# A change to a kernel

A Trainium2 kernel in Tile for eight cores. Each change is traced through the code before it is run; then its result is given, and at the end why.

## The inputs

From the reference program:

~~~python
D_MODEL = 1024
BATCH = 1
SEQ = 1024
DEPTH = 1
HEAD_DIM = 64
D_MIX = D_MODEL
DIFF_HEADS = (3 * D_MIX) // (8 * HEAD_DIM)
DIFF_DV = HEAD_DIM
DIFF_DK = HEAD_DIM // 2
DSA_HEADS = (3 * D_MIX) // (8 * HEAD_DIM)
DSA_DH = HEAD_DIM
DSA_LATENT = 2 * HEAD_DIM
N_IDX_HEADS = 8
D_IDX = 64
DSA_TOPK_MAX = 256
RET_HEADS = D_MIX // HEAD_DIM - DIFF_HEADS - DSA_HEADS
RET_DK = HEAD_DIM
RET_DV = HEAD_DIM
RET_CHUNK = 128
Q_BLOCK = 128
ROPE_BASE = 10000.0
NORM_EPS = 1e-6
NEG = -1e30
IDX_SCALE = (N_IDX_HEADS ** -0.5) * (D_IDX ** -0.5)
IN_SIZES = (
    DIFF_HEADS * 2 * DIFF_DK,
    DIFF_HEADS * 2 * DIFF_DK,
    DIFF_HEADS * DIFF_DV,
    DSA_HEADS * DSA_DH,
    DSA_LATENT,
    N_IDX_HEADS * D_IDX,
    D_IDX,
    N_IDX_HEADS,
    RET_HEADS * RET_DK,
    RET_HEADS * RET_DK,
    RET_HEADS * RET_DV,
    D_MIX,
)
IN_COLS = sum(IN_SIZES)
kernel_name = "hymba_style_diff_dsa_retention_trunk"
_drawn_inputs = setup_float32
def setup_float32(seed: int = 0) -> dict:
    key = jax.random.key(0)
    ks = jax.random.split(key, 11)
    f32 = jnp.float32
    x = jax.random.normal(ks[0], (BATCH, SEQ, D_MODEL), f32)
    attn_norm = 1.0 + 0.02 * jax.random.normal(ks[1], (DEPTH, D_MODEL), f32)
    w_in = jax.random.normal(ks[2], (DEPTH, D_MODEL, IN_COLS), f32) * D_MODEL ** -0.5
    diff_lambda = 0.1 * jax.random.normal(ks[3], (DEPTH, 4, DIFF_DK), f32)
    diff_norm = 1.0 + 0.02 * jax.random.normal(ks[4], (DEPTH, DIFF_DV), f32)
    kv_norm = 1.0 + 0.02 * jax.random.normal(ks[5], (DEPTH, DSA_LATENT), f32)
    w_uk = jax.random.normal(ks[6], (DEPTH, DSA_HEADS, DSA_DH, DSA_LATENT), f32) * DSA_LATENT ** -0.5
    w_uv = jax.random.normal(ks[7], (DEPTH, DSA_HEADS, DSA_LATENT, DSA_DH), f32) * DSA_LATENT ** -0.5
    ret_norm = 1.0 + 0.02 * jax.random.normal(ks[8], (DEPTH, RET_DV), f32)
    w_out = jax.random.normal(ks[9], (DEPTH, D_MIX, D_MODEL), f32) * (D_MIX ** -0.5) * (2 * DEPTH) ** -0.5
    final_norm = 1.0 + 0.02 * jax.random.normal(ks[10], (D_MODEL,), f32)
    return {"x": x, "attn_norm": attn_norm, "w_in": w_in, "diff_lambda": diff_lambda,
            "diff_norm": diff_norm, "kv_norm": kv_norm, "w_uk": w_uk, "w_uv": w_uv,
            "ret_norm": ret_norm, "w_out": w_out, "final_norm": final_norm}
def setup_float32(seed=0):
    import zlib
    import numpy as np
    out = dict(_drawn_inputs(seed))
    spreads = {}
    factors = {'attn_norm': 4.254,
     'diff_lambda': 3.831,
     'diff_norm': 8.0,
     'kv_norm': 8.0,
     'ret_norm': 8.0,
     'final_norm': 2.922}
    for name, (base, spread) in spreads.items():
        noise = np.random.default_rng([zlib.crc32(name.encode()), seed]).standard_normal(out[name].shape)
        drawn = base * np.exp(spread * noise) if base else spread * noise
        out[name] = __import__('jax').numpy.asarray(drawn.astype(out[name].dtype))
    for name, factor in factors.items():
        out[name] = (out[name] * factor).astype(out[name].dtype)
    return out
def setup_inputs():
    return {k: jnp.asarray(v).astype(jnp.bfloat16) for k, v in setup_float32(0).items()}
~~~

## The kernel

This version passes the check below. Parts that the changes do not touch are left out, as marked.

~~~python
import math
import ml_dtypes
import numpy as np
import concourse.bass as bass
from concourse import mybir
from concourse.libnrt import PhysicalAddress, get_dma_mask_from_physical, logical_to_physical_core_id
BF = mybir.dt.bfloat16
F32 = mybir.dt.float32
FH = mybir.dt.float16
A = mybir.AluOpType
AF = mybir.ActivationFunctionType
AX = mybir.AxisListType
NB = 16
C_DQ, C_DK, C_DV, C_SQ, C_CKV, C_IQ, C_IK, C_IW = 0, 384, 768, 1152, 1536, 1664, 2176, 2240
C_RQ, C_RK, C_RV, C_G, C_END = 2248, 2504, 2760, 3016, 4040
EPS = 1e-6
NEG = -1e30
def input_shard_spec():
    return {}
def tables():
    S = 1024
    t = np.arange(128)
# ... lines 23 to 44 left out
def kernel(tc, ins, outs):
    nc = tc.nc
    V, S, P, T = nc.vector, nc.scalar, nc.gpsimd, nc.tensor
    ALL = [list(range(8))]
# ... lines 49 to 52 left out
    iot_d = nc.inline_tensor(np.tile(np.arange(8, dtype=np.float32) * 1e30, (128, 1)).astype(np.float32), name="iot")
    import contextlib
    with contextlib.ExitStack() as es:
# ... lines 56 to 58 left out
        ET = mybir.EngineType
        def t_(shape, dt=F32, name=None, tag=None):
            return sb.tile(shape, dt, name=name, tag=tag or name)
        def mm(shape=(128, 512), dt=F32, name="mm"):
            return ps.tile(list(shape), dt, name=name, tag="mm", bufs=2)
        def acc(shape=(128, 512), dt=F32, name="acc"):
            return ps.tile(list(shape), dt, name=name, tag="acc", bufs=2)
        def s2():
            return ps.tile([128, 2, 512], F32, name="s2", tag="s2", bufs=2)
# ... lines 68 to 71 left out
        def wtile(name, c0, c1):
            return t_([128, 8, c1 - c0], BF, name)
        def wload(w, c0, c1, k0, k1):
            ld(out=w[:, k0:k1, :], in_=wv[:, k0:k1, c0:c1])
        def after(w, dep):
            V.tensor_copy(w, dep)
# ... lines 78 to 99 left out
        def bload(off, ap, n):
            ld(out=small[:, off:off + n], in_=ap.partition_broadcast(128))
# ... lines 102 to 111 left out
        wE = wtile("wE", C_SQ, C_CKV)
        wG = wtile("wG", C_G, C_END)
        wO = t_([128, 8, 1024], BF, "wO")
        wuk = t_([128, 3, 128], BF, "wuk")
        wuv = t_([128, 6, 64], BF, "wuv")
        onesb = t_([128, 128], BF, "onesb")
        V.memset(onesb[:], 1.0)
        warm = t_([128, 512], BF, "warm")
        V.memset(warm[:], 0.0)
        S.activation(warm[0:1, 0:1], onesb[0:1, 0:1], AF.Exp)
        wp = acc()
        for _ in range(11):
            T.matmul(wp[:], onesb[:], warm[:], start=True, stop=True)
        eighth = t_([128, 1], FH, "eighth")
        V.memset(eighth[:], 0.125)
# ... lines 127 to 146 left out
        NR = 8
# ... lines 148 to 154 left out
        V.tensor_copy(idb[:], idf[:])
        idh = t_([128, 128], FH, "idh")
        V.tensor_copy(idh[:], idf[:])
        def rstd(out, ssq, scale, n):
            P.tensor_scalar(out, ssq, scale, EPS, A.mult, A.add)
            P.tensor_tensor(out, out, mhalf[:, :n], A.pow)
        gt = mm((128, 8), BF, "gt")
        T.transpose(gt[:], gcol8[:], idb[0:8, 0:8])
        gcol = t_([128, 8], F32, "gcol")
        V.tensor_copy(gcol[:], gt[:])
        xt = mm((128, 8, 128), BF, "xt")
        for k in range(8):
            T.transpose(xt[:, k, :], x_sb[:, k * 128:(k + 1) * 128], idb[:])
        for _ in range(9):
            T.matmul(wp[:], onesb[:], warm[:], start=True, stop=True)
        junk = t_([128, 1024], BF, "junk")
        ssq = t_([128, 1], F32, "ssq")
# ... lines 172 to 182 left out
        for e in range(2):
            q = slice(4 * e, 4 * e + 4)
            V.tensor_tensor(xg[:, q], xt[:, q], gcol[:, q].unsqueeze(2).to_broadcast([128, 4, 128]), A.mult)
            S.copy(xh[:, q], xg[:, q])
        for e in range(2):
            q = slice(4 * e, 4 * e + 4)
            V.tensor_tensor(xl[:, q], xg[:, q], xh[:, q], A.subtract)
        iq_p = mm()
        ik_p = acc()
        def iproj(o, c0, c1, h, ks):
            for k in ks:
                T.matmul(o[:, :c1 - c0], (xh, xl)[h][:, k, :], wA[:, k, c0 - C_CKV:c1 - C_CKV],
                         start=(h == 0 and k == 0), stop=(h == 1 and k == 7))
        iproj(ik_p, C_IK, C_RQ, 0, range(8))
        iproj(iq_p, C_IQ, C_IK, 0, range(4))
        rb = acc()
        T.matmul(rb[:, :128], onesf[:], dg[:], start=True, stop=True)
        iproj(ik_p, C_IK, C_RQ, 1, range(8))
        iproj(iq_p, C_IQ, C_IK, 0, range(4, 8))
# ... lines 202 to 213 left out
        ik_mine = t_([128, 2, 128], BF, "ik_mine")
        S.copy(ik_mine[:], ikt[:])
        n1 = cc1.remote_dma_broadcast_einops(ik_all[:].rearrange("p r a t -> p r (a t)"), ik_mine[:].rearrange("p a t -> p (a t)"),
                                             remote_sem=cc1.sems[0], repeat="R p f -> S p R f")
# ... lines 218 to 232 left out
        iqv = iq_p[:].rearrange("p (h d) -> p h d", h=8)
        S.copy(iqs[:, :, 0, :], iqv)
        after(wD[0:1, 0, 0:1], iqs[0:1, 0, 0, 0:1])
        V.tensor_tensor(iqs[:, :, 1, :], iqv, iqs[:, :, 0, :], A.subtract)
        ck_p = mm()
        for k in range(8):
            T.matmul(ck_p[:, 0:128], uT[:, k, :], wA[:, k, 0:128], start=(k == 0), stop=(k == 7))
# ... lines 240 to 242 left out
        def dk_mm(cks):
            for c, k in cks:
                T.matmul(dk_p[0:96, c * 128:(c + 1) * 128], wB[:, k, c * 96:(c + 1) * 96], uT[:, k, :],
                         start=(k == 0), stop=(k == 7))
# ... lines 247 to 256 left out
        for g in range(2):
            S.copy(iqT[:, 4 * g:4 * g + 4], iqt[:, 4 * g:4 * g + 4])
        V.scalar_tensor_tensor(mV[:, 390:518], ck_p[:, 0:128], crs[:], small[:, 1088:1216], A.mult, A.mult)
        dk_mm(cks[20:])
        S.copy(mT[0:96, 0:4, :], dk_p[0:96, :].rearrange("p (c t) -> p c t", c=4))
        r2, r3 = cc2.sems
        n2_ = cc2.remote_dma_broadcast_einops(aT[:].rearrange("p r a t -> p r (a t)"), mT[:].rearrange("p a t -> p (a t)"),
# ... lines 264 to 268 left out
        def head(h):
# ... lines 270 to 273 left out
            else:
                sps = [mm()[:], mm()[:]]
            for g in range(2):
                T.matmul(sps[g], iqT[:, h, :], ik_all[:, g * 4:g * 4 + 4, 0, :], start=True, stop=False)
                T.matmul(sps[g], iqT[:, h, :], ik_all[:, g * 4:g * 4 + 4, 1, :], start=False, stop=True)
            rl = rls if h == 7 else wk.tile([128, 1024], F32, name="rl")
            if heads[0] % 3:
# ... lines 281 to 286 left out
            else:
                o = sums[h]
                V.scalar_tensor_tensor(o[:], rl[:], sg[:, h:h + 1], fc[:, 0:1024] if h == 0 else o[:], A.mult, A.add)
        def pafter(w, dep):
            P.tensor_copy(w, dep)
# ... lines 292 to 298 left out
        def dq_mm(cks):
            for c, k in cks:
                T.matmul(dq_p[0:96, c * 128:(c + 1) * 128], wD[:, k, c * 96:(c + 1) * 96], uT[:, k, :],
                         start=(k == 0), stop=(k == 7))
# ... lines 303 to 308 left out
        dq_mm(cks[20:])
        dv_p = mm()
        for k in range(8):
            T.matmul(dv_p[:, 0:384], uT[:, k, :], wV[:, k, :], start=(k == 0), stop=(k == 7))
# ... lines 313 to 315 left out
        def reorder(dst, src):
            P.tensor_copy(dst, src.rearrange("p r (j i) -> p j r i", j=8))
# ... lines 318 to 320 left out
        for a in range(3):
            S.mul(qD[a * 32:a * 32 + 32, :, a, :], dq_p[a * 32:a * 32 + 32, :].rearrange("p (c t) -> p c t", c=4), 32 ** -0.5)
        S.copy(mV[:, 0:390].rearrange("p (h e) -> p h e", h=6)[:, :, 0:64], dv_p[:, 0:384].rearrange("p (h e) -> p h e", h=6))
        n3_ = cc2.remote_dma_broadcast_einops(aV[:], mV[:], remote_sem=r3, repeat="R (j i) f -> S (R i) j f",
                                              sizes={"j": 8, "i": NB})
        cc2.wait_inc(r3, n3_, acquire=[aV[:]])
        c2.__exit__(None, None, None)
        aR = t_([128, 8, 2, 128], BF, "aR", "xg")
        aW = t_([128, 8, 256], FH, "aW")
        co3 = tc.collective(replica_groups=ALL, shared_outs=[aR[:], aW[:]], sems=2)
        cc3 = co3.__enter__()
        mx = t_([128, 1], F32, "mx")
        V.tensor_tensor_reduce(score[:], score[:], rls[:], 1.0, -1e37, A.add, A.max, mx[:])
        lo = t_([128, 1], F32, "lo")
        jf = junk
        jb = t_([128, 1024], BF, "jb", "xl")
        V.tensor_tensor_reduce(jf[:], score[:], cbp[:], 1.0, 1e30, A.add, A.min, lo[:])
        pafter(wG[0:1, 0, 0:1], mV[0:1, 0:1])
        pafter(wG[0:1, 0, 512:513], mV[0:1, 0:1])
        pafter(wE[0:1, 0, 0:1], mV[0:1, 0:1])
        for g in range(2):
            ld(out=wG[:, :, 512 * g:512 * g + 512], in_=wv[:, :, C_G + 512 * g:C_G + 512 * g + 512])
        wload(wE, C_SQ, C_CKV, 0, 8)
        ld(out=wuk[:], in_=ins["w_uk"][0].rearrange("(c p) d r -> (p d) c r", p=2))
        ld(out=wuv[:], in_=ins["w_uv"][0].rearrange("h r d -> r h d"))
        def kT(c, j, p1=128):
            if c == 4:
                return cT[:, j, :]
            k, c = (kA, c) if c < 3 else (kA3, 0) if c == 3 else (kR, c - 5)
            return k[0:p1, c, j].rearrange("p r i -> p (r i)")
# ... lines 351 to 355 left out
        P.tensor_single_scalar(nst[:], stp[:], -1.0, A.mult)
        cnt = t_([128, 1], F32, "cnt")
        an = t_([128, 1], F32, "an")
        n2 = t_([128, 1], F32, "n2")
        mm_ = t_([128, 1], F32, "mm_")
        base = t_([128, 2], F32, "base")
        t1 = t_([128, 1], F32, "t1")
        m3 = t_([128, 2], F32, "m3")
        V.tensor_single_scalar(m3[:, 0:1], mx[:], 2.0 / 3, A.mult)
        V.tensor_single_scalar(m3[:, 1:2], mx[:], 1.0 / 3, A.mult)
        V.scalar_tensor_tensor(n2[:], lo[:], -1.0 / 3, m3[:, 0:1], A.mult, A.subtract)
        V.scalar_tensor_tensor(t1[:], lo[:], 2.0 / 3, m3[:, 1:2], A.mult, A.add)
        def probes(r):
            S.activation(jf[:], score[:], AF.Sign, bias=n2[:], accum_out=an[:])
            V.tensor_scalar(jb[:], score[:], t1[:], None, A.is_ge, A.add, accum_out=cnt[:])
            V.scalar_tensor_tensor(base[:, 0:1], stp[:, r:r + 1], -2.0 / 3 if r < NR - 1 else -1.25, t1[:], A.mult, A.add)
            V.scalar_tensor_tensor(base[:, 1:2], stp[:, r:r + 1], 1.0 / 3 if r < NR - 1 else 1.25, t1[:], A.mult, A.subtract)
        def narrow(r):
            V.tensor_single_scalar(an[:], an[:], -512.0, A.is_ge)
            V.scalar_tensor_tensor(mm_[:], cnt[:], 256.0, an[:], A.is_ge, A.add)
            V.scalar_tensor_tensor(n2[:], mm_[:], nst[:, r:r + 1], base[:, 1:2], A.mult, A.add)
            V.scalar_tensor_tensor(t1[:], mm_[:], stp[:, r:r + 1], base[:, 0:1], A.mult, A.add)
        acd = t_([128, 12, 128], BF, "acd")
        def diff_scores(j, pr, p1):
            n = 128 - NB * j
            sp = s2()
            for b in range(2):
                c = 2 * pr + b
                T.matmul(sp[:, b, 0:3 * n], kT(c, j, p1), qD[0:p1, c, :, NB * j:128], start=True, stop=False)
                T.matmul(sp[:, b, 0:3 * n].rearrange("p (a t) -> p a t", a=3)[:, :, 0:NB], bc[:, 0:128],
                         id6[:, 0:3, NB * j:NB * j + NB], start=False, stop=True)
            return sp[:, :, 0:3 * n].rearrange("p b (a t) -> p b a t", a=3)
        def diff_max(j, pr, direct=False):
            sv = diff_scores(j, pr, 96)
            dst = acd[:, 6 * pr:6 * pr + 6, NB * j:128].rearrange("p (b a) t -> p b a t", b=2)
            if j == 0:
                S.copy(dst, sv)
            elif direct:
                todo.append((dst, sv))
            else:
                tv = wk.tile([128, 2, 3, 128 - NB * j], BF, name="tv", bufs=4)
                S.copy(tv[:], sv)
                todo.append((dst, tv[:]))
        todo = []
        def fold():
            dst, tv = todo.pop(0)
            V.tensor_tensor(dst, tv, dst, A.max)
        do = [None, None]
        def diff_exp(j, pr):
            pT = pTs[j % 4]
            if do[pr] is None:
                do[pr] = acc()
            sv = diff_scores(j, pr, 128)
            S.activation(pT[:, 6 * pr:6 * pr + 6, NB * j:128].rearrange("p (b a) t -> p b a t", b=2), sv, AF.Exp)
        def diff_pv(j, pr):
            pT = pTs[j % 4]
            for m in range(6):
                h = 3 * pr + m // 2
                T.matmul(do[pr][:, m * 65:(m + 1) * 65], pT[:, 6 * pr + m, :], aV[:, j, h * 65:h * 65 + 65],
                         start=(j == 7 and m == 0), stop=(j == 0), skip_group_check=True)
        rT = t_([128, 8, 4, 128], BF, "rT", "wC")
        rps = {}
        def ret_mm(j):
            n = 128 - NB * j
            if j:
                P.memset(rT[:, j, :, 0:NB * j], 0.0)
            rp = rps[j] = mm()
            for c in range(2):
                T.matmul(rp[:, c * 2 * n:(c + 1) * 2 * n], kT(5 + c, j), rqB[:, c, :, NB * j:128], start=True, stop=True)
        def ret_ev(j, dve):
            n = 128 - NB * j
            (V.tensor_copy if dve else S.copy)(rT[:, j, :, NB * j:128], rps[j][:, 0:4 * n].rearrange("p (h t) -> p h t", h=4))
            dgv = rT[:, j, :, NB * j:NB * j + NB]
            P.tensor_tensor(dgv, dgv, bc[:, 128:].unsqueeze(1).to_broadcast([128, 4, NB]), A.mult)
        sqT = t_([128, 3, 128], FH, "sqT")
        qlT = t_([128, 6, 128], FH, "qlT")
        cT = t_([128, 8, 128], FH, "cT", "iqs")
        gts = t_([128, 1024], F32, "gts")
        y = t_([128, 1024], FH, "y")
        yT = t_([128, 8, 128], FH, "yT", "iqT")
        gps = [None, None]
        def gate_mm(g, ks=range(8)):
            if ks[0] == 0:
                gps[g] = mm()
            for k in ks:
                T.matmul(gps[g][:], uT[:, k, :], wG[:, k, g * 512:(g + 1) * 512], start=(k == 0), stop=(k == 7))
        def gate_act(g):
            th_ = t_([128, 512], F32, f"th{g}", "jb2" if g else "cbp")
            gv = gts[:, g * 512:(g + 1) * 512]
            S.activation(th_[:], gps[g][:], AF.Tanh, scale=0.5)
            S.copy(gv, gps[g][:])
            P.tensor_tensor(th_[:], th_[:], gv, A.mult)
            P.tensor_tensor(gv, th_[:], gv, A.add)
        def head_norm(o, n, gate, dst, i):
            sq2 = t_([128, n, 64], F32, f"sq2{i}")
            ss = t_([128, n], F32, f"ss{i}")
            P.tensor_tensor(sq2[:], o, o, A.mult)
            def red():
                V.tensor_reduce(ss[:], sq2[:], AX.X, A.add)
            def fin():
                rstd(ss[:], ss[:], 1.0 / 64, n)
                P.tensor_tensor(sq2[:], o, gate, A.mult)
                P.tensor_tensor(dst, sq2[:], ss[:].unsqueeze(2).to_broadcast([128, n, 64]), A.mult)
            return red, fin
        nv = t_([128, 2, 64], F32, "nv")
        lv = small[:, 1280:1408].rearrange("p (a b d) -> p a b d", a=2, b=2)
        lp = t_([128, 2, 32], F32, "lp")
        ls = t_([128, 2], F32, "ls")
        nlam = t_([128, 1], F32, "nlam")
        P.tensor_single_scalar(nv[:, 0, :], small[:, 1024:1088], 0.5 * 0.8, A.mult)
        P.tensor_single_scalar(nv[:, 1, :], small[:, 1216:1280], 0.5, A.mult)
        P.tensor_tensor(lp[:], lv[:, :, 0], lv[:, :, 1], A.mult)
        rqk = t_([128, 8, 2, 32], F32, "rqk")
        cosT = fc[:, 1024:1280].rearrange("p (h d) -> p h d", h=8)
        sinT = fc[:, 1280:1536].rearrange("p (h d) -> p h d", h=8)
        ro = t_([128, 8, 2, 32], BF, "ro")
        rof = ro[:].rearrange("p h a d -> p (h a d)")
        ra = t_([128, 8, 32], F32, "ra")
        rb1 = t_([128, 8, 32], F32, "rb1")
        ra2 = t_([128, 8, 32], F32, "ra2")
        rb2 = t_([128, 8, 32], F32, "rb2")
        def rotate(q):
            P.tensor_tensor(ra[:, q], rqk[:, q, 0], cosT[:, q], A.mult)
            P.tensor_tensor(rb1[:, q], rqk[:, q, 1], sinT[:, q], A.mult)
            P.tensor_tensor(ro[:, q, 0], ra[:, q], rb1[:, q], A.subtract)
            P.tensor_tensor(ra2[:, q], rqk[:, q, 0], sinT[:, q], A.mult)
            P.tensor_tensor(rb2[:, q], rqk[:, q, 1], cosT[:, q], A.mult)
            P.tensor_tensor(ro[:, q, 1], ra2[:, q], rb2[:, q], A.add)
        sqp = [None]
        def sq_mm():
            sq_p = sqp[0] = mm()
            for c in range(3):
                for k in range(8):
                    T.matmul(sq_p[:, c * 128:(c + 1) * 128], wE[:, k, c * 128:(c + 1) * 128], uT[:, k, :],
                             start=(k == 0), stop=(k == 7))
        qlp = []
        def ql_mm():
            for g in range(2):
                ql_p = mm()
                qlp.append(ql_p)
                for m in range(3):
                    h = 2 * m + g
                    p0 = (h % 2) * 64
                    T.matmul(ql_p[:, m * 128:(m + 1) * 128], wuk[p0:p0 + 64, h // 2, :], sqT[p0:p0 + 64, h // 2, :],
                             start=True, stop=True)
        def ql_ev():
            for g in range(2):
                V.tensor_single_scalar(qlT[:, g:6:2, :], qlp[g][:, 0:384].rearrange("p (h t) -> p h t", h=3), 64 ** -0.5, A.mult)
        units = [(j, pr) for j in range(8) for pr in range(2)]
        pos = [0]
        def maxes(n, direct=False):
            for j, pr in units[pos[0]:pos[0] + n]:
                diff_max(j, pr, direct)
            pos[0] += n
        def folds(n):
            for _ in range(n):
                fold()
        eu = [(j, pr) for pr in range(2) for j in range(7, -1, -1)]
        epos = [0, 0]
        def exps(n):
            for _ in range(n):
                if epos[0] < 16:
                    diff_exp(*eu[epos[0]])
                    epos[0] += 1
                while epos[1] < epos[0] - 2:
                    diff_pv(*eu[epos[1]])
                    epos[1] += 1
        def pvs():
            while epos[1] < epos[0]:
                diff_pv(*eu[epos[1]])
                epos[1] += 1
        maxes(4)
        rqk_p = mm()
        for k in range(8):
            T.matmul(rqk_p[:], uT[:, k, :], wC[:, k, 0:512], start=(k == 0), stop=(k == 7))
        probes(0)
        maxes(2, True)
        S.copy(rqk[:], rqk_p[:].rearrange("p (h a d) -> p h a d", h=8, a=2))
        rotate(slice(4, 8))
        folds(4)
        maxes(2)
        rv_p = mm()
        for k in range(8):
            T.matmul(rv_p[:, 0:256], uT[:, k, :], wC[:, k, 512:768], start=(k == 0), stop=(k == 7))
        narrow(0)
        probes(1)
        S.copy(mW[:], rv_p[:, 0:256])
        maxes(2)
        folds(4)
        rt = mm((128, 2, 128), BF, "rt")
        for c in range(2):
            T.transpose(rt[:, c, :], rof[:, 256 + c * 128:384 + c * 128], idb[:])
        S.copy(mR[:], rt[:])
        maxes(2)
        r4, r5 = cc3.sems
        n4 = cc3.remote_dma_broadcast_einops(aR[:].rearrange("p r a t -> p r (a t)"), mR[:].rearrange("p a t -> p (a t)"),
                                             remote_sem=r4, repeat="R p f -> S p R f")
        n5 = cc3.remote_dma_broadcast_einops(aW[:], mW[:], remote_sem=r5, repeat="R (j i) f -> S (R i) j f",
                                             sizes={"j": 8, "i": NB})
        for g in range(2):
            pafter(wO[0:1, 4 * g, 0:1], mR[0:1, 0, 0:1])
            ld(out=wO[:, 4 * g:4 * g + 4, :], in_=wov[:, 4 * g:4 * g + 4, :])
        bload(0, ins["final_norm"][:], 1024)
        rotate(slice(0, 4))
        gate_mm(0)
        narrow(1)
        probes(2)
        maxes(4, True)
        folds(len(todo))
        gate_act(0)
        ct = mm((128, 8, 128), FH, "ct")
        for j in range(8):
            T.transpose(ct[:, j, :], aV[:, j, 390:518], idh[:])
        narrow(2)
        at = ps.tile([128, 12, 128], BF, name="at", tag="s2", bufs=2)
        for m in range(12):
            T.transpose(at[:, m, :], acd[:, m, :], idb[:])
        cc3.wait_inc(r4, n4, acquire=[aR[:]])
        cc3.wait_inc(r5, n5, acquire=[aW[:]])
        co3.__exit__(None, None, None)
        for c in range(2):
            reorder(kR[:, c], aR[:, :, c, :])
        probes(3)
        S.copy(cT[:], ct[:])
        V.tensor_reduce(nmd[:, :, 0:67:33], at[:].rearrange("p (c a) t -> p c a t", c=4), AX.X, A.max, negate=True)
        gate_mm(1)
        rt2 = mm((128, 2, 128), BF, "rt2")
        for c in range(2):
            T.transpose(rt2[:, c, :], rof[:, c * 128:c * 128 + 128], idb[:])
        gate_act(1)
        narrow(3)
        probes(4)
        for pr in range(2):
            np_ = s2()
            for b in range(2):
                c = 2 * pr + b
                for a in range(3):
                    T.matmul(np_[96:128, b, a * 128:(a + 1) * 128], nmd[:, c, a * 32:(a + 1) * 32], idb[:], start=True, stop=True)
            S.copy(qD[96:128, 2 * pr:2 * pr + 2, :, :], np_[96:128, :, 0:384].rearrange("p b (a t) -> p b a t", a=3))
        sq_mm()
        for a in range(2):
            S.copy(rqB[a * 64:a * 64 + 64, :, a, :], rt2[a * 64:a * 64 + 64, :, :])
        V.tensor_reduce(ls[:], lp[:], AX.X, A.add)
        S.activation(ls[:], ls[:], AF.Exp)
        P.tensor_tensor(nlam[:], ls[:, 1:2], ls[:, 0:1], A.subtract)
        P.tensor_single_scalar(nlam[:], nlam[:], -(0.8 - 0.6 * math.exp(0.0)), A.add)
        ga = gts[:, 0:384].rearrange("p (h d) -> p h d", h=6)
        gb = gts[:, 384:768].rearrange("p (h d) -> p h d", h=6)
        gc = gts[:, 768:1024].rearrange("p (h d) -> p h d", h=4)
        P.tensor_tensor(gc, gc, nv[:, 1:2, :].to_broadcast([128, 4, 64]), A.mult)
        P.tensor_tensor(ga, ga, nv[:, 0:1, :].to_broadcast([128, 6, 64]), A.mult)
        narrow(4)
        probes(5)
        S.copy(sqT[:], sqp[0][:, 0:384].rearrange("p (c t) -> p c t", c=3))
        exps(3)
        ql_mm()
        exps(1)
        narrow(5)
        probes(6)
        ql_ev()
        exps(3)
        ret_mm(0)
        ret_mm(1)
        narrow(6)
        probes(7)
        ret_ev(0, True)
        ret_ev(1, True)
        exps(3)
        ret_mm(2)
        ret_mm(3)
        narrow(7)
        lo = t1
        S.activation(jf[:], score[:], AF.Sign, bias=n2[:], accum_out=an[:])
        ret_ev(2, False)
        ret_ev(3, False)
        ret_mm(4)
        ret_mm(5)
        exps(2)
        ret_ev(4, False)
        ret_ev(5, False)
        ret_mm(6)
        ret_mm(7)
        exps(1)
        ret_ev(6, False)
        ret_ev(7, False)
        z = t_([128, 1024], F32, "z", "ik_all")
        V.tensor_scalar(z[:], score[:], lo[:], 3 * NEG, A.is_lt, A.mult)
        V.tensor_tensor(z[:], z[:], score[:], A.subtract)
        e_ = t_([128, 1], F32, "e_")
        V.tensor_scalar(e_[:], an[:], 0.5e30, 256.5e30, A.mult, A.add)
        z8 = t_([128, 8], F32, "z8")
        V.max(z8[:], z[:])
        e2 = t_([128, 1], F32, "e2")
        V.tensor_single_scalar(e2[:], e_[:], 0.5e30, A.max)
        few = t_([128, 1], F32, "few")
        V.tensor_scalar(few[:], e_[:], -0.25e30, -1e29, A.is_lt, A.mult)
        pen = t_([128, 8], F32, "pen")
        V.scalar_tensor_tensor(pen[:], iot[:], e2[:], z8[:], A.subtract, A.max)
        nthr = t_([128, 1], F32, "nthr")
        V.tensor_reduce(nthr[:], pen[:], AX.X, A.min)
        thr = t_([128, 1], F32, "thr")
        V.scalar_tensor_tensor(thr[:], nthr[:], -1.0, few[:], A.mult, A.add)
        maskb = t_([128, 8, 8, NB], BF, "maskb", "rqk")
        for js in (slice(0, 2), slice(2, 8)):
            V.tensor_scalar(maskb[:, js], score[:].rearrange("p (r j i) -> p j r i", r=8, j=8)[:, js], thr[:], NEG, A.is_lt, A.mult)
        exps(1)
        ro_p = mm()
        for j in range(8):
            for h in range(4):
                T.matmul(ro_p[:, h * 64:(h + 1) * 64], rT[:, j, h, :], aW[:, j, h * 64:(h + 1) * 64],
                         start=(j == 0 and h == 0), stop=(j == 7), skip_group_check=True)
        exps(2)
        acs = t_([128, 6, 128], BF, "acs", "acd")
        scA = t_([128, 2496], F32, "scA", "wA")
        scB = t_([128, 960], F32, "scB", "wD")
        sc = []
        o = 0
        for j in range(8):
            if j == 4:
                o = 0
            n = 6 * (128 - NB * j)
            sc.append((scA if j < 4 else scB)[:, o:o + n].rearrange("p (h t) -> p h t", h=6))
            o += n
        def dsa_max(j):
            n = 128 - NB * j
            sp = s2()
            mk = maskb[:, j].rearrange("p r i -> p (r i)")
            for b in range(2):
                o = sp[:, b, 0:3 * n]
                T.matmul(o, kT(4, j), qlT[:, 3 * b:3 * b + 3, NB * j:128], start=True, stop=False)
                T.matmul(o, mk, id6[:, 0:3, NB * j:128], start=False, stop=True)
            sv = sp[:, :, 0:3 * n].rearrange("p b (a t) -> p b a t", a=3)
            S.copy(sc[j].rearrange("p (b a) t -> p b a t", b=2), sv)
            dv = acs[:, :, NB * j:128]
            if j == 0:
                S.copy(acs[:, :, 0:NB], sc[0][:, :, 0:NB])
            else:
                V.tensor_tensor(dv, sc[j], sc[0][:, :, NB:128] if j == 1 else dv, A.max)
        rd = t_([128, 2, 6], F32, "rd")
        od = t_([128, 6, 64], F32, "od")
        dt1 = t_([128, 2, 6, 64], F32, "dt1", "wE")
        def divide(pr):
            dov = do[pr][:, 0:390].rearrange("p (m e) -> p m e", e=65)
            V.reciprocal(rd[:, pr], dov[:, :, 64])
            rdo = rd[:, pr].rearrange("p (h c) -> p h c", c=2)[:, :, 1]
            V.tensor_scalar(rdo, rdo, nlam[:], None, A.mult)
            def rest():
                V.tensor_tensor(dt1[:, pr], dov[:, :, 0:64], rd[:, pr].unsqueeze(2).to_broadcast([128, 6, 64]), A.mult)
            return rest
        dsa_max(0)
        orr = t_([128, 4, 64], F32, "orr")
        S.copy(orr[:], ro_p[:, 0:256].rearrange("p (h d) -> p h d", h=4))
        pvs()
        divide(0)()
        na = head_norm(orr[:], 4, gc, y[:, 768:1024].rearrange("p (h d) -> p h d", h=4), 0)
        for j in range(1, 8):
            dsa_max(j)
            if j == 3:
                na[0]()
                na[1]()
        op = [acc(), acc()]
        def oproj(ks, last=False):
            for g in range(2):
                for k in ks:
                    T.matmul(op[g][:], yT[:, k, :], wO[:, k, g * 512:(g + 1) * 512], start=False, stop=(last and k == ks[-1]))
        at2 = [None, None]
        nms = t_([128, 6], F32, "nms")
        dm = t_([128, 6, 128], BF, "dm")
        mb = s2()
        for b in range(2):
            at2[b] = mm((128, 3, 128), BF, "at2")
            for m in range(3):
                T.transpose(at2[b][:, m, :], acs[:, 3 * b + m, :], idb[:])
        dv1 = divide(1)
        yt = mm((128, 2, 128), FH, "yt")
        for b in range(2):
            h3 = slice(3 * b, 3 * b + 3)
            V.tensor_reduce(nms[:, h3], at2[b][:], AX.X, A.max, negate=True)
            if b == 0:
                for h in range(3):
                    S.mul(dm[:, h], idb[:], nms[:, h:h + 1])
                for k in range(2):
                    T.transpose(yt[:, k, :], y[:, (6 + k) * 128:(7 + k) * 128], idh[:])
            else:
                V.tensor_tensor(dm[:, h3], id6[:, 0:3], nms[:, h3].unsqueeze(2).to_broadcast([128, 3, 128]), A.mult)
            T.matmul(mb[:, b, 0:384], onesb[:], dm[:, h3], start=True, stop=True)
        dv1()
        for g in range(2):
            T.matmul(op[g][:], idb[:], x_sb[:, g * 512:(g + 1) * 512], start=True, stop=False)
        S.copy(yT[:, 6:8, :], yt[:])
        dtv = dt1[:].rearrange("p b (h c) d -> p (b h) c d", c=2)
        P.tensor_tensor(od[:], dtv[:, :, 0], dtv[:, :, 1], A.add)
        nb = head_norm(od[:], 6, ga, y[:, 0:384].rearrange("p (h d) -> p h d", h=6), 1)
        oproj((6,))
        yt = mm((128, 3, 128), FH, "yt")
        ol = s2()
        lr = mm((128, 8))
        def dsa_exp(j):
            mv = mb[:, :, 0:384].rearrange("p b (a t) -> p b a t", a=3)[:, :, :, NB * j:128]
            pT = pTs[j % 4][:, 6 * (j // 4):6 * (j // 4) + 6, NB * j:128]
            if j < 2:
                for b in range(2):
                    h3 = slice(3 * b, 3 * b + 3)
                    V.tensor_tensor(sc[j][:, h3], sc[j][:, h3], mv[:, b], A.add)
                    S.activation(pT[:, h3], sc[j][:, h3], AF.Exp)
            else:
                sv = sc[j].rearrange("p (b a) t -> p b a t", b=2)
                V.tensor_tensor(sv, sv, mv, A.add)
                S.activation(pT, sc[j], AF.Exp)
        def dsa_pv(j):
            pT = pTs[j % 4][:, 6 * (j // 4):6 * (j // 4) + 6]
            for b in range(2):
                T.matmul(ol[:, b, 0:384].rearrange("p (a t) -> p a t", a=3)[:, :, NB * j:128], aV[:, j, 390:518],
                         pT[:, 3 * b:3 * b + 3, NB * j:128], start=(j == 0), stop=(j == 7), skip_group_check=True)
            q0 = (0, 0, 0, 0, 64, 64, 96, 96)[j]
            for h in range(6):
                T.matmul(lr[q0:128, h:h + 1], pT[:, h, q0:128], eighth[:], start=(j == 0 and h == 0), stop=(j == 7),
                         skip_group_check=True)
        for j, q0 in ((5, 64), (7, 96)):
            P.memset(pTs[j % 4][:, 6:12, q0:NB * j], 0.0)
        oa = t_([128, 8, 1024], BF, "oa", "wG")
        P.memset(oa[:], 0.0)
        c4 = tc.collective(replica_groups=ALL, shared_outs=[oa[:]], sems=4)
        cc4 = c4.__enter__()
        dsa_exp(0)
        dsa_exp(1)
        dsa_pv(0)
        dsa_exp(2)
        dsa_pv(1)
        dsa_exp(3)
        nb[0]()
        nb[1]()
        dsa_pv(2)
        dsa_exp(4)
        dsa_pv(3)
        oproj((7,))
        dsa_exp(5)
        dsa_pv(4)
        dsa_exp(6)
        dsa_pv(5)
        dsa_exp(7)
        dsa_pv(6)
        dsa_pv(7)
        for k in range(3):
            T.transpose(yt[:, k, :], y[:, k * 128:(k + 1) * 128], idh[:])
        olT = t_([128, 6, 128], FH, "olT", "dm")
        S.mul(olT[:, 0:3], ol[:, 0, 0:384].rearrange("p (a t) -> p a t", a=3), 0.0625)
        V.tensor_single_scalar(olT[:, 3:6], ol[:, 1, 0:384].rearrange("p (a t) -> p a t", a=3), 0.0625, A.mult)
        S.copy(yT[:, 0:3, :], yt[:])
        S.activation(junk[0:1, 0:1], onesb[0:1, 0:1], AF.Sqrt)
        rl = t_([128, 6], F32, "rl_")
        V.reciprocal(rl[:], lr[:, 0:6])
        V.tensor_tensor(gb, gb, rl[:].unsqueeze(2).to_broadcast([128, 6, 64]), A.mult)
        ob = mm()
        for h in range(6):
            T.matmul(ob[:, h * 64:h * 64 + 64], olT[:, h, :], wuv[:, h, :], start=True, stop=True, skip_group_check=True)
        yd = y[:, 384:768].rearrange("p (h d) -> p h d", h=6)
        obv = ob[:, 0:384].rearrange("p (h d) -> p h d", h=6)
        for hs in (slice(0, 2), slice(2, 6)):
            V.tensor_tensor(yd[:, hs], obv[:, hs], gb[:, hs], A.mult)
        oproj((0, 1))
        yt3 = mm((128, 3, 128), FH, "yt3")
        for i in range(3):
            T.transpose(yt3[:, i, :], y[:, (3 + i) * 128:(4 + i) * 128], idh[:])
            if i == 0:
                S.copy(yT[:, 3, :], yt3[:, 0])
        S.copy(yT[:, 4:6, :], yt3[:, 1:3])
        oproj((2, 3, 4, 5), True)
        fsq = t_([128, 3], F32, "fsq")
        hn = t_([128, 1024], F32, "hn", "score")
        om = t_([128, 1024], BF, "om", "xh")
        frs = t_([128, 1], F32, "frs")
        for g in range(2):
            S.activation(junk[:, g * 512:(g + 1) * 512], op[g][:], AF.Square, accum_out=fsq[:, g:g + 1])
            V.tensor_tensor(hn[:, g * 512:(g + 1) * 512], op[g][:], small[:, g * 512:(g + 1) * 512], A.mult)
            if g == 0:
                V.tensor_scalar(fsq[:, 2:3], fsq[:, 0:1], 1.0 / 1024, EPS, A.mult, A.add)
        S.activation(frs[:], fsq[:, 1:2], AF.Sqrt, bias=fsq[:, 2:3], scale=1.0 / 1024)
        V.reciprocal(frs[:], frs[:])
        V.tensor_scalar(om[:, 0:640], hn[:, 0:640], frs[:], None, A.mult)
        S.mul(om[:, 640:1024], hn[:, 640:1024], frs[:])
        ov = outs[0][0].rearrange("(j r i) d -> r j i d", j=8, r=8, i=NB)
        ms.close()
        for arm in tc.SwitchCoreId([ET.Pool]):
            rank = arm.logical % 8
            def at(logical):
                return logical_to_physical_core_id(logical, arm.node_id_4, trn_type="TRN2")
            def some(mask):
                on = [e for e in range(16) if mask >> e & 1][:8]
                return sum(1 << e for e in on)
            me, to = at(arm.logical), at(arm.logical - rank)
            pt = PhysicalAddress.from_phys(to, node_id=arm.node_id_4)
            if rank:
                for r in range(4):
                    cc4.remote_sem_update(cc4.sems[r], pid=arm.pa.pnc, routing_id=arm.pa.rid, dma_engine_mask=get_dma_mask_from_physical(me, me))
            cc4.remote_dma(oa[:, rank, :], om[:], remote_sem=cc4.sems[rank // 2], pid=pt.pnc,
                           routing_id=pt.rid, dma_engine_mask=some(get_dma_mask_from_physical(me, to)))
        for r in range(4):
            cc4.wait_inc(cc4.sems[r], 16, acquire=[oa[:, 2 * r:2 * r + 2, :]])
        c4.__exit__(None, None, None)
        for r in range(8):
            ld(out=ov[r], in_=oa[:, r, :])
~~~

## The check

Each version is built for the chip and then run in the instruction-level simulator with its race detector on. The run must end, and the outputs must be finite and agree with the reference within bounds. A version can fail by a data race, a semaphore race, a deadlock, NaN or inf, wrong values, a read of memory that it has not written, or a refusal by the build. The simulator fills memory that was never written with NaN and refuses most reads of bytes that still belong to an earlier tile. Tile gives a tile its slot at its first write; tiles of one tag take their slots in the order in which the code first writes them, while other ready work may be reordered; a deadlock over slots is found when the kernel is built. The race detector takes semaphore waits and drains, with what follows from them, as order. Queue order serves between TensorE's matmuls and transposes, except in the row-tile case below; on another engine it does not order a compute instruction's write after an earlier compute instruction's read, whatever the distance. It also counts as data races, when nothing orders them, two engines on one PSUM bank and 32-partition quadrant, reads included; two matmuls from different row tiles of one tiling mode into one bank and quadrant; and two Pool instructions in which different Q7 cores both read or both write the same 16 partitions, the cores being counted from each operand's start partition. A wait on an engine's compute instruction covers its earlier compute instructions. Most reads of SBUF or PSUM bytes last written under another tensor's name are refused, padding included.

## Change 1, to the kernel above

~~~diff
--- before.py
+++ after.py
@@ -407,6 +407,9 @@
                 do[pr] = acc()
             sv = diff_scores(j, pr, 128)
             S.activation(pT[:, 6 * pr:6 * pr + 6, NB * j:128].rearrange("p (b a) t -> p b a t", b=2), sv, AF.Exp)
+        def busy(n):
+            for _ in range(n):
+                T.matmul(do[0][:, 390:512], onesb[:], warm[:, 0:122], start=False, stop=False, skip_group_check=True)
         def diff_pv(j, pr):
             pT = pTs[j % 4]
             for m in range(6):
@@ -417,8 +420,6 @@
         rps = {}
         def ret_mm(j):
             n = 128 - NB * j
-            if j:
-                P.memset(rT[:, j, :, 0:NB * j], 0.0)
             rp = rps[j] = mm()
             for c in range(2):
                 T.matmul(rp[:, c * 2 * n:(c + 1) * 2 * n], kT(5 + c, j), rqB[:, c, :, NB * j:128], start=True, stop=True)
@@ -604,43 +605,50 @@
         gc = gts[:, 768:1024].rearrange("p (h d) -> p h d", h=4)
         P.tensor_tensor(gc, gc, nv[:, 1:2, :].to_broadcast([128, 4, 64]), A.mult)
         P.tensor_tensor(ga, ga, nv[:, 0:1, :].to_broadcast([128, 6, 64]), A.mult)
+        for j in range(1, 8):
+            P.memset(rT[:, j, :, 0:NB * j], 0.0)
+        oa = t_([128, 8, 1024], BF, "oa", "wG")
+        def oa_zero(n):
+            for _ in range(n):
+                P.memset(oa[:, oaz[0], :], 0.0)
+                oaz[0] += 1
+        oaz = [0]
+        oa_zero(4)
         narrow(4)
         probes(5)
+        exps(2)
+        busy(8)
         S.copy(sqT[:], sqp[0][:, 0:384].rearrange("p (c t) -> p c t", c=3))
-        exps(3)
+        exps(2)
         ql_mm()
-        exps(1)
+        busy(4)
         narrow(5)
         probes(6)
         ql_ev()
-        exps(3)
+        exps(2)
+        busy(6)
         ret_mm(0)
         ret_mm(1)
         narrow(6)
         probes(7)
         ret_ev(0, True)
-        ret_ev(1, True)
-        exps(3)
+        exps(2)
+        busy(4)
         ret_mm(2)
-        ret_mm(3)
+        oa_zero(2)
         narrow(7)
         lo = t1
+        exps(1)
         S.activation(jf[:], score[:], AF.Sign, bias=n2[:], accum_out=an[:])
-        ret_ev(2, False)
-        ret_ev(3, False)
-        ret_mm(4)
-        ret_mm(5)
-        exps(2)
-        ret_ev(4, False)
-        ret_ev(5, False)
-        ret_mm(6)
-        ret_mm(7)
         exps(1)
-        ret_ev(6, False)
-        ret_ev(7, False)
         z = t_([128, 1024], F32, "z", "ik_all")
         V.tensor_scalar(z[:], score[:], lo[:], 3 * NEG, A.is_lt, A.mult)
         V.tensor_tensor(z[:], z[:], score[:], A.subtract)
+        ret_ev(1, True)
+        ret_ev(2, True)
+        ret_mm(3)
+        ret_mm(4)
+        exps(2)
         e_ = t_([128, 1], F32, "e_")
         V.tensor_scalar(e_[:], an[:], 0.5e30, 256.5e30, A.mult, A.add)
         z8 = t_([128, 8], F32, "z8")
@@ -653,17 +661,21 @@
         V.scalar_tensor_tensor(pen[:], iot[:], e2[:], z8[:], A.subtract, A.max)
         nthr = t_([128, 1], F32, "nthr")
         V.tensor_reduce(nthr[:], pen[:], AX.X, A.min)
+        ret_ev(3, False)
+        ret_ev(4, False)
+        ret_mm(5)
+        ret_mm(6)
+        exps(1)
         thr = t_([128, 1], F32, "thr")
         V.scalar_tensor_tensor(thr[:], nthr[:], -1.0, few[:], A.mult, A.add)
         maskb = t_([128, 8, 8, NB], BF, "maskb", "rqk")
         for js in (slice(0, 2), slice(2, 8)):
             V.tensor_scalar(maskb[:, js], score[:].rearrange("p (r j i) -> p j r i", r=8, j=8)[:, js], thr[:], NEG, A.is_lt, A.mult)
+        ret_ev(5, False)
+        ret_ev(6, False)
+        ret_mm(7)
         exps(1)
-        ro_p = mm()
-        for j in range(8):
-            for h in range(4):
-                T.matmul(ro_p[:, h * 64:(h + 1) * 64], rT[:, j, h, :], aW[:, j, h * 64:(h + 1) * 64],
-                         start=(j == 0 and h == 0), stop=(j == 7), skip_group_check=True)
+        ret_ev(7, False)
         exps(2)
         acs = t_([128, 6, 128], BF, "acs", "acd")
         scA = t_([128, 2496], F32, "scA", "wA")
@@ -702,22 +714,36 @@
             def rest():
                 V.tensor_tensor(dt1[:, pr], dov[:, :, 0:64], rd[:, pr].unsqueeze(2).to_broadcast([128, 6, 64]), A.mult)
             return rest
+        divide(0)()
         dsa_max(0)
+        pvs()
+        ro_p = mm()
+        for j in range(8):
+            for h in range(4):
+                T.matmul(ro_p[:, h * 64:(h + 1) * 64], rT[:, j, h, :], aW[:, j, h * 64:(h + 1) * 64],
+                         start=(j == 0 and h == 0), stop=(j == 7), skip_group_check=True)
+        dsa_max(1)
         orr = t_([128, 4, 64], F32, "orr")
         S.copy(orr[:], ro_p[:, 0:256].rearrange("p (h d) -> p h d", h=4))
-        pvs()
-        divide(0)()
         na = head_norm(orr[:], 4, gc, y[:, 768:1024].rearrange("p (h d) -> p h d", h=4), 0)
-        for j in range(1, 8):
+        dsa_max(2)
+        divide(1)()
+        dtv = dt1[:].rearrange("p b (h c) d -> p (b h) c d", c=2)
+        dsa_max(3)
+        na[0]()
+        na[1]()
+        P.tensor_tensor(od[:], dtv[:, :, 0], dtv[:, :, 1], A.add)
+        nb = head_norm(od[:], 6, ga, y[:, 0:384].rearrange("p (h d) -> p h d", h=6), 1)
+        for j in range(4, 8):
             dsa_max(j)
-            if j == 3:
-                na[0]()
-                na[1]()
+        oa_zero(2)
         op = [acc(), acc()]
         def oproj(ks, last=False):
             for g in range(2):
                 for k in ks:
                     T.matmul(op[g][:], yT[:, k, :], wO[:, k, g * 512:(g + 1) * 512], start=False, stop=(last and k == ks[-1]))
+        for _ in range(4):
+            T.matmul(op[0][:], onesb[:], warm[:], start=True, stop=True)
         at2 = [None, None]
         nms = t_([128, 6], F32, "nms")
         dm = t_([128, 6, 128], BF, "dm")
@@ -726,7 +752,6 @@
             at2[b] = mm((128, 3, 128), BF, "at2")
             for m in range(3):
                 T.transpose(at2[b][:, m, :], acs[:, 3 * b + m, :], idb[:])
-        dv1 = divide(1)
         yt = mm((128, 2, 128), FH, "yt")
         for b in range(2):
             h3 = slice(3 * b, 3 * b + 3)
@@ -739,13 +764,9 @@
             else:
                 V.tensor_tensor(dm[:, h3], id6[:, 0:3], nms[:, h3].unsqueeze(2).to_broadcast([128, 3, 128]), A.mult)
             T.matmul(mb[:, b, 0:384], onesb[:], dm[:, h3], start=True, stop=True)
-        dv1()
         for g in range(2):
             T.matmul(op[g][:], idb[:], x_sb[:, g * 512:(g + 1) * 512], start=True, stop=False)
         S.copy(yT[:, 6:8, :], yt[:])
-        dtv = dt1[:].rearrange("p b (h c) d -> p (b h) c d", c=2)
-        P.tensor_tensor(od[:], dtv[:, :, 0], dtv[:, :, 1], A.add)
-        nb = head_norm(od[:], 6, ga, y[:, 0:384].rearrange("p (h d) -> p h d", h=6), 1)
         oproj((6,))
         yt = mm((128, 3, 128), FH, "yt")
         ol = s2()
@@ -773,18 +794,16 @@
                          skip_group_check=True)
         for j, q0 in ((5, 64), (7, 96)):
             P.memset(pTs[j % 4][:, 6:12, q0:NB * j], 0.0)
-        oa = t_([128, 8, 1024], BF, "oa", "wG")
-        P.memset(oa[:], 0.0)
         c4 = tc.collective(replica_groups=ALL, shared_outs=[oa[:]], sems=4)
         cc4 = c4.__enter__()
         dsa_exp(0)
         dsa_exp(1)
+        nb[0]()
+        nb[1]()
         dsa_pv(0)
         dsa_exp(2)
         dsa_pv(1)
         dsa_exp(3)
-        nb[0]()
-        nb[1]()
         dsa_pv(2)
         dsa_exp(4)
         dsa_pv(3)
@@ -794,26 +813,27 @@
         dsa_exp(6)
         dsa_pv(5)
         dsa_exp(7)
+        for k in range(3):
+            T.transpose(yt[:, k, :], y[:, k * 128:(k + 1) * 128], idh[:])
+        V.tensor_copy(yT[:, 0:3, :], yt[:])
         dsa_pv(6)
         dsa_pv(7)
-        for k in range(3):
-            T.transpose(yt[:, k, :], y[:, k * 128:(k + 1) * 128], idh[:])
         olT = t_([128, 6, 128], FH, "olT", "dm")
         S.mul(olT[:, 0:3], ol[:, 0, 0:384].rearrange("p (a t) -> p a t", a=3), 0.0625)
         V.tensor_single_scalar(olT[:, 3:6], ol[:, 1, 0:384].rearrange("p (a t) -> p a t", a=3), 0.0625, A.mult)
-        S.copy(yT[:, 0:3, :], yt[:])
         S.activation(junk[0:1, 0:1], onesb[0:1, 0:1], AF.Sqrt)
         rl = t_([128, 6], F32, "rl_")
         V.reciprocal(rl[:], lr[:, 0:6])
         V.tensor_tensor(gb, gb, rl[:].unsqueeze(2).to_broadcast([128, 6, 64]), A.mult)
         ob = mm()
+        oproj((0,))
         for h in range(6):
             T.matmul(ob[:, h * 64:h * 64 + 64], olT[:, h, :], wuv[:, h, :], start=True, stop=True, skip_group_check=True)
         yd = y[:, 384:768].rearrange("p (h d) -> p h d", h=6)
         obv = ob[:, 0:384].rearrange("p (h d) -> p h d", h=6)
         for hs in (slice(0, 2), slice(2, 6)):
             V.tensor_tensor(yd[:, hs], obv[:, hs], gb[:, hs], A.mult)
-        oproj((0, 1))
+        oproj((1,))
         yt3 = mm((128, 3, 128), FH, "yt3")
         for i in range(3):
             T.transpose(yt3[:, i, :], y[:, (3 + i) * 128:(4 + i) * 128], idh[:])
~~~

### Trace

1. Hunks in order.
 - New `busy(n)`: PE matmuls into `do[0][:, 390:512]`, the acc tag, with `start=False`.
 - `ret_mm` loses its Pool memset of `rT`.
 - A new block holds seven `rT` memsets, `oa` (tag "wG") and `oa_zero`, with 4 rows zeroed at once.
 - `exps`, `busy`, `ret_mm`, `ret_ev` and `oa_zero(2)` are respaced between the probes, the `z` chain and `maskb`.
 - `ro_p` moves behind `dsa_max(0)` and `pvs()`; `divide(0)`, `divide(1)`, `od` and `nb` move earlier.
 - `oa_zero(2)` and four warm matmuls into `op[0]` are added.
 - The old `divide(1)`, `od`, `nb` and whole-`oa` memset go.
 - `nb[0]`/`nb[1]` move before `dsa_pv(0)`; the `yt` transposes and a V copy move before `dsa_pv(6)`.
 - `oproj((0, 1))` is split around the `ob` matmuls.

2. `exps` count. The calls are 2, 2, 2, 2, 1, 1, 2, 1, 1, 2, with running totals 2, 4, 6, 8, 9, 10, 12, 13, 14, 16. All 16 units are issued. `diff_pv` lags by two, so 14 are issued by the last `exps`, and `pvs()` issues the last two, (1,1) and (0,1). `divide(0)()` reads `do[0]`, whose last unit is `eu[7]` = (0,0), issued when the total reaches 10. It therefore comes before `divide(0)`. `divide(1)()` follows `pvs()`, so `do[1]` is whole.

3. `busy` operands. `onesb` [128,128] BF and `warm[:, 0:122]` BF are SBUF operands; 122 fp32 columns starting at 390 end at 512, inside one bank. `warm` is not all zeros, because `S.activation(warm[0:1, 0:1], onesb[0:1, 0:1], AF.Exp)` puts e in one element. Column 390 therefore gains about 2.72 per overwriting or adding matmul, which is finite. `divide` reads `do[pr][:, 0:390]` only, so columns 390 to 511 never reach a result.

4. Do the `busy` calls damage the running sums? At totals 4, 6 and 8, `diff_pv` has started `do[0]` with `start=(j == 7 and m == 0)`. `start=False` clears nothing, and by the Trainium skill's PSUM page a matmul sets bits only on its own columns, across the written quadrants. Columns 0 to 389 keep both bits and data. The last `busy` is at total 8 and the last pv of `do[0]` at 10, so the tile is still live. All these writers are full-array matmuls on TensorE, where queue order serves.

5. The first `busy(8)` comes at total 2, when no `diff_pv` has run: `while epos[1] < epos[0] - 2` gives 0 < 0. It is therefore the first write of `do[0]`, with no preceding start. What do the bits say? Where an earlier tile left them set, the matmul adds onto that tile's words; where clear, it overwrites. Printed acc tenants are `wp`, `ik_p` and `rb`. `ik_p` starts with 72 columns and `rb` with 128, and each start clears the whole bank, so behind either of them columns 390 up are clear.
 - `dq_p` and `dk_p` are allocated in lines left out. Both write 96 partitions; a c=3 start would leave columns 384 to 511 set on quadrants 0 to 2. `dq_p` spans calls of `head`, which takes two mm slots in one branch, so it is probably acc as well.
 - An add onto finite stale words is then possible in columns nobody reads. The next step, `eu[0]` with m=0, clears the bits again. No result value can depend on it. What remains is whether the simulator counts the accumulation as a refused read of an earlier tile; the printed lines do not settle which tile precedes.

6. `rT`, tag "wC". Its first write is now the memset for j=1. The last `wC` readers are the `rqk_p` and `rv_p` matmuls, both earlier. Memsets cover 0:16j for j=1..7; `ret_ev` covers 16j:128 for every j, j=0 included. `ro_p` reads all 128 columns after `ret_ev(7)`. Coverage is complete, and every Pool operand here starts at partition 0, so each Q7 core keeps its own rows.

7. `oa`, tag "wG". `gate_mm(1)`, the last `wG` reader, stands earlier. `oaz` runs 0..3, then 4..5, then 6..7: eight rows, all before `c4` is entered with `shared_outs=[oa[:]]`. The list `oaz` is assigned after the function but before its first call. The size stays 16 KiB in the same tag.

8. mm slots (two).
 - `gps[1]` is freed by `gate_act(1)`, `rt2` by the `rqB` copies, and `sq_p` by the `sqT` copy before `ql_mm`.
 - `ql_ev` frees both ql tiles before `ret_mm(0)` and `(1)`. `ret_ev(0)` precedes `ret_mm(2)`; `ret_ev(1)`, `(2)` precede `(3)`, `(4)`; `ret_ev(3)`, `(4)` precede `(5)`, `(6)`; `ret_ev(5)`, `(6)` precede `(7)`.
 - `ro_p` follows `ret_ev(7)`, and `orr` frees it before the at2 tiles.
 - The three-block `yt` is first written after `lr`, as its transposes follow `dsa_pv(0)` to `dsa_pv(5)`. `ob` takes `yt`'s slot after the V copy; `yt3` takes `lr`'s after the reciprocal. No instruction waits on a later release.

9. acc slots. `op[0]` is first written by the warm matmuls, after `divide(0)()` and `divide(1)()` have consumed both do tiles. The later `idb` matmul has `start=True`, so the warm product does not remain in `op[0]`; `op[1]` starts there too.

10. Early `divide`, `od`, `nb`. `dt1` (tag "wE") is first written after `sq_mm`, the last printed reader of `wE`. `rd`, `od` and `dt1` are declared before `divide(0)()`. `nlam` was computed on Pool long before. `dtv` covers both halves, written by `divide(0)` and `divide(1)` before the Pool add. No Pool operand is in PSUM: `od`, `orr` and `dt1` are SBUF.

11. `yt` transposes before `dsa_pv(6)` read `y[:, 0:384]`, written by `nb[1]()`, which is issued ahead of `dsa_pv(0)`. `nb`'s Pool work needs `ss` from V and `ga`, neither waiting on PE's later work. `V.tensor_copy(yT[:, 0:3, :], yt[:])` reads PSUM and writes SBUF, which is legal on V. `oproj((0,))` reads `yT` block 0 after it, `oproj((1,))` block 1; `wO` is unchanged.

12. `dsa_max` order remains 0 to 7, so `acs` is seeded by j=0, then folded. `ro_p` and `pvs` between them touch other banks. The final Sign activation still precedes `e_`, and `lo = t1` stands after `narrow(7)`.

13. Weighing. Counts, slots and coverage all close. The riskiest new access is the first `busy(8)`, an unstarted matmul into a reused acc bank. Its columns never enter `dov`, which stops at 390, and the start at `eu[0]` resets the bits. A refusal as a stale read is the one remaining way to fail, and it depends on unprinted tenants and on how accumulation is checked. The forecast is a pass with moderate confidence.

Verdict before the run: it passes the check (chance of passing: 66 in 100).

### Result

The version read memory that it had not written, or went out of bounds.

~~~text
concourse.bass_interp.WorkerFailure: Worker process crashed during simulation: 1 (exit code 1), 5 (exit code 1), 6 (exit code 1), 7 (exit code 1), 8 (exit code 1)
Worker 1 raised RuntimeError: Attempt to read data for psum tensor acc_877 (id: 50) accessed memory that's potentially conflicting with
- acc_319 (line 65, id: 9)
(The other workers' errors are in this exception's `raised`, and on stderr.)
~~~

## Trying a fix

Step 5, with step 13's remaining doubt, found this. In the message `acc_877`, likely `do[0]`, is read where `acc_319` left its words: the unstarted `busy(8)` adds to them. The first `busy` must start its bank; later ones must not, since they follow `diff_pv`.

~~~diff
--- before.py
+++ after.py
@@ -410,5 +410,5 @@
         def busy(n):
             for _ in range(n):
-                T.matmul(do[0][:, 390:512], onesb[:], warm[:, 0:122], start=False, stop=False, skip_group_check=True)
+                T.matmul(do[0][:, 390:512], onesb[:], warm[:, 0:122], start=(epos[1] == 0), stop=False, skip_group_check=True)
         def diff_pv(j, pr):
             pT = pTs[j % 4]
~~~

At `busy(8)` `epos[1]` is 0, so its matmuls clear the bits and overwrite. At the later calls it is 2, 4 and 6, so no sum loses its bits; the start of `eu[0]` has cleared columns 390 to 511 by then. The new risk would be a starting `busy` matmul placed behind a `diff_pv`, but it is written first. A second fault hidden in the moved work weighs more. Chance of passing: 86 in 100.

The patched version passed the check.

The run confirms the cause. The patch changes the start flag of `busy` alone, which writes `do[0]` only, so "likely `do[0]`" is settled; which `acc()` call made `acc_319`, the tile that left the words, is not, since some of those calls stand in lines left out. "The first `busy` must start its bank" is too strong: a first `busy` behind the start of `eu[0]` would also do. The patch cures the read and gives up none of the change. The patched version was not run on a chip.

## Why change 1 failed

The PSUM page decides this: without `first_mm`, a matmul adds where the bit is set, and the add uses the old word. The checker follows those bits and refuses bytes of an earlier tile.

Before the change the tile's first write was the start of `eu[0]` at j == 7, m == 0, which cleared the bits of the whole bank on all four quadrants.

By the code, a chip's results would not change (not run): `divide` stops at column 390, and that start clears the bits. Only the checker objects.

The trace in hindsight. Step 5 reached the exact access, then rested on "No result value can depend on it", although the check refuses the read itself, whatever the columns are used for.

Step 13 carried the same weighing into the forecast and made the refusal a leftover. The printed rule on reads of an earlier tile's bytes, with the PSUM page's add-where-set rule, should have made it the leading fault. Step 5 had itself found that `dq_mm` and `dk_mm` can leave columns 384 to 511 set on three quadrants.

Step 4's verdict on the `busy` calls at totals 4, 6 and 8 agrees with the patched version, where those calls still run with `start=False`.

To carry over. When filler matmuls with `start=False` are added to a PSUM tile, count whether a matmul with `start=True` reaches that bank and those quadrants first within this tile's life. If none does, and no other engine has written those columns within this tile's life, the add reads the earlier tenant where its bits are set, and the checker refuses this even in columns that nothing reads.
